# Rework of the input staging (x loads, forget columns, row squares, order of the value units) and of the split of the last output columns across engines

A Trainium2 kernel in raw Bass, reviewed for correctness before it was run.

## The reference

~~~python
import math
import jax, jax.numpy as jnp
from jax import lax
import numpy as np
D_MODEL = 1024
BATCH = 1
SEQ = 256
DEPTH = 1
HEAD_DIM = 64
FOX_HEADS = 8
MOBA_HEADS = 8
FOX_WIDTH = FOX_HEADS * HEAD_DIM
MOBA_WIDTH = MOBA_HEADS * HEAD_DIM
MIX_WIDTH = FOX_WIDTH + MOBA_WIDTH
IN_WIDTH = 4 * FOX_WIDTH + FOX_HEADS + 4 * MOBA_WIDTH
FOX_Q_BLOCK = 128
MOBA_BLOCK = 256
MOBA_TOPK = 3
MOBA_Q_CHUNK = 16
RMS_EPS = 1e-6
kernel_name = "hybrid_fox_moba_block"
def rms_norm(x, g):
    xf = x.astype(jnp.float32)
    y = xf * lax.rsqrt(jnp.mean(xf * xf, axis=-1, keepdims=True) + RMS_EPS)
    return (y * g.astype(jnp.float32)).astype(x.dtype)
def alibi_slopes(n_heads):
    return jnp.asarray(2.0 ** (-8.0 * np.arange(1, n_heads + 1) / n_heads), dtype=jnp.float32)
def split_heads(t, n_heads):
    b, s, _ = t.shape
    return t.reshape(b, s, n_heads, HEAD_DIM).transpose(0, 2, 1, 3)
def merge_heads(t):
    b, h, s, d = t.shape
    return t.transpose(0, 2, 1, 3).reshape(b, s, h * d)
def fox_attention(q, k, v, log_f):
    S = q.shape[2]
    F = jnp.cumsum(log_f, axis=-1)
    scale = HEAD_DIM ** -0.5
    outs = []
    for start in range(0, S, FOX_Q_BLOCK):
        end = start + FOX_Q_BLOCK
        qb = q[:, :, start:end]
        kb = k[:, :, :end]
        vb = v[:, :, :end]
        logits = jnp.einsum('bhtd,bhsd->bhts', qb, kb, preferred_element_type=jnp.float32) * scale
        logits = logits + F[:, :, start:end, None] - F[:, :, None, :end]
        t_pos = jnp.arange(start, end)[:, None]
        s_pos = jnp.arange(end)[None, :]
        logits = jnp.where(s_pos <= t_pos, logits, -jnp.inf)
        p = jax.nn.softmax(logits, axis=-1)
        outs.append(jnp.einsum('bhts,bhsd->bhtd', p.astype(v.dtype), vb))
    return jnp.concatenate(outs, axis=2)
def moba_attention(q, k, v, slopes):
    B, H, S, d = q.shape
    nb = -(-S // MOBA_BLOCK)
    pad = nb * MOBA_BLOCK - S
    kp = jnp.pad(k, ((0, 0), (0, 0), (0, pad), (0, 0)))
    vp = jnp.pad(v, ((0, 0), (0, 0), (0, pad), (0, 0)))
    kblk = kp.reshape(B, H, nb, MOBA_BLOCK, d)
    vblk = vp.reshape(B, H, nb, MOBA_BLOCK, d)
    kmean = jnp.mean(kblk.astype(jnp.float32), axis=3)
    n_sel = min(MOBA_TOPK, nb - 1)
    scale = HEAD_DIM ** -0.5
    n_chunks = S // MOBA_Q_CHUNK
    b_idx = jnp.arange(B)[:, None, None, None]
    h_idx = jnp.arange(H)[None, :, None, None]
    blk_ids = jnp.arange(nb)
    in_blk = jnp.arange(MOBA_BLOCK)
    def chunk_fn(c):
        start = c * MOBA_Q_CHUNK
        qc = lax.dynamic_slice_in_dim(q, start, MOBA_Q_CHUNK, axis=2)
        t_pos = start + jnp.arange(MOBA_Q_CHUNK)
        qblk = start // MOBA_BLOCK
        own_start = qblk * MOBA_BLOCK
        k_own = lax.dynamic_slice_in_dim(kp, own_start, MOBA_BLOCK, axis=2)
        v_own = lax.dynamic_slice_in_dim(vp, own_start, MOBA_BLOCK, axis=2)
        s_own = own_start + in_blk
        dist_own = (t_pos[:, None] - s_own[None, :]).astype(jnp.float32)
        lg_own = jnp.einsum('bhqd,bhkd->bhqk', qc, k_own, preferred_element_type=jnp.float32) * scale
        lg_own = lg_own - slopes[:, None, None] * dist_own
        lg_own = jnp.where(s_own[None, :] <= t_pos[:, None], lg_own, -jnp.inf)
        if n_sel == 0:
            p_own = jax.nn.softmax(lg_own, axis=-1)
            return jnp.einsum('bhqk,bhkd->bhqd', p_own.astype(v.dtype), v_own)
        gate = jnp.einsum('bhqd,bhnd->bhqn', qc.astype(jnp.float32), kmean)
        gate = jnp.where(blk_ids < qblk, gate, -jnp.inf)
        _, sel = lax.top_k(gate, n_sel)
        sel_valid = sel < qblk
        k_sel = kblk[b_idx, h_idx, sel]
        v_sel = vblk[b_idx, h_idx, sel]
        s_sel = sel[..., None] * MOBA_BLOCK + in_blk
        dist_sel = (t_pos[None, None, :, None, None] - s_sel).astype(jnp.float32)
        lg_sel = jnp.einsum('bhqd,bhqnkd->bhqnk', qc, k_sel, preferred_element_type=jnp.float32) * scale
        lg_sel = lg_sel - slopes[None, :, None, None, None] * dist_sel
        lg_sel = jnp.where(sel_valid[..., None], lg_sel, -jnp.inf)
        lg_sel = lg_sel.reshape(B, H, MOBA_Q_CHUNK, n_sel * MOBA_BLOCK)
        p = jax.nn.softmax(jnp.concatenate([lg_sel, lg_own], axis=-1), axis=-1).astype(v.dtype)
        p_sel = p[..., :n_sel * MOBA_BLOCK].reshape(B, H, MOBA_Q_CHUNK, n_sel, MOBA_BLOCK)
        p_own = p[..., n_sel * MOBA_BLOCK:]
        return (jnp.einsum('bhqnk,bhqnkd->bhqd', p_sel, v_sel)
                + jnp.einsum('bhqk,bhkd->bhqd', p_own, v_own))
    outs = lax.map(chunk_fn, jnp.arange(n_chunks))
    return outs.transpose(1, 2, 0, 3, 4).reshape(B, H, S, d)
def setup_inputs(seed: int = 0) -> dict:
    key = jax.random.key(seed)
    kx, k1, k2, k3, k4, k5 = jax.random.split(key, 6)
    x = jax.random.normal(kx, (BATCH, SEQ, D_MODEL), jnp.float32)
    norm_pre_g = 1.0 + 0.02 * jax.random.normal(k1, (DEPTH, D_MODEL), jnp.float32)
    w_in = jax.random.normal(k2, (DEPTH, D_MODEL, IN_WIDTH), jnp.float32) * D_MODEL ** -0.5
    fox_forget_b = jax.random.uniform(k3, (DEPTH, FOX_HEADS), jnp.float32, minval=1.0, maxval=5.0)
    w_out = jax.random.normal(k4, (DEPTH, MIX_WIDTH, D_MODEL), jnp.float32) * MIX_WIDTH ** -0.5
    norm_post_g = 1.0 + 0.02 * jax.random.normal(k5, (DEPTH, D_MODEL), jnp.float32)
    return {"x": x, "norm_pre_g": norm_pre_g, "w_in": w_in, "fox_forget_b": fox_forget_b,
            "w_out": w_out, "norm_post_g": norm_post_g}
def reference(x, norm_pre_g, w_in, fox_forget_b, w_out, norm_post_g):
    sizes = [FOX_WIDTH] * 4 + [FOX_HEADS] + [MOBA_WIDTH] * 4
    offsets = [int(o) for o in np.cumsum(sizes)[:-1]]
    slopes = alibi_slopes(MOBA_HEADS)
    for layer in range(DEPTH):
        h = rms_norm(x, norm_pre_g[layer])
        proj = jnp.einsum('bsd,de->bse', h, w_in[layer])
        q_a, k_a, v_a, g_a, f_a, q_b, k_b, v_b, g_b = jnp.split(proj, offsets, axis=-1)
        log_f = jax.nn.log_sigmoid((f_a + fox_forget_b[layer]).astype(jnp.float32))
        y_a = fox_attention(split_heads(q_a, FOX_HEADS), split_heads(k_a, FOX_HEADS),
                            split_heads(v_a, FOX_HEADS), log_f.transpose(0, 2, 1))
        y_a = merge_heads(y_a) * jax.nn.silu(g_a)
        y_b = moba_attention(split_heads(q_b, MOBA_HEADS), split_heads(k_b, MOBA_HEADS),
                             split_heads(v_b, MOBA_HEADS), slopes)
        y_b = merge_heads(y_b) * jax.nn.silu(g_b)
        y = jnp.einsum('bse,ed->bsd', jnp.concatenate([y_a, y_b], axis=-1), w_out[layer])
        x = x + rms_norm(y, norm_post_g[layer])
    return x
_drawn_inputs = setup_inputs
def setup_inputs(seed=0):
    import zlib
    import numpy as np
    out = dict(_drawn_inputs(seed))
    spreads = {}
    factors = {}
    for name, (base, spread) in spreads.items():
        noise = np.random.default_rng([zlib.crc32(name.encode()), seed]).standard_normal(out[name].shape)
        drawn = base * np.exp(spread * noise) if base else spread * noise
        out[name] = __import__('jax').numpy.asarray(drawn.astype(out[name].dtype))
    for name, factor in factors.items():
        out[name] = (out[name] * factor).astype(out[name].dtype)
    return out
~~~

## The kernel before

This version passed the check below.

Parts that the change does not touch are left out, as marked.

~~~python
from contextlib import ExitStack
import concourse.bass as bass
from concourse import mybir
F32 = mybir.dt.float32
F32R = mybir.dt.float32r
ALU = mybir.AluOpType
ACT = mybir.ActivationFunctionType
P = 128
SEQ = 256
D_MODEL = 1024
HEAD_DIM = 64
HEADS = 8
KT = D_MODEL // P
TT = SEQ // P
PAIRS = 2 * HEADS // 2
FOX_PAIRS = HEADS // 2
HALF = D_MODEL // 2
UNIT = 1024
V_UNITS = KT
V_WIDTH = D_MODEL + HEADS
V_PITCH = 1056
V_GROUPS = ((0, HALF), (HALF, HALF + SEQ), (HALF + SEQ, V_WIDTH))
PIECES = (((0, SEQ), (SEQ, HALF), (HALF, HALF + SEQ), (HALF + SEQ, V_WIDTH)), ((0, HALF), (HALF, V_WIDTH)))
PIECED = len(PIECES)
G_UNITS, QK_UNITS = PAIRS, 2 * PAIRS
UNITS = V_UNITS + G_UNITS + QK_UNITS
QK_0 = V_UNITS + G_UNITS
RING = 4
OUT_OWN = 4
EPS = 1e-6
SCALE = HEAD_DIM ** -0.5
MASKED = -1e32
PARTS = ("hi", "lo")
X_LOADS = ((0, 1), (1, 2), (2, 4), (4, 6), (6, 8))
WARM_UP = 12
N_CONST = 4
PASSES = ((0, 0), (0, 1), (1, 0))
V_PASSES = ((0, 0), (1, 0), (0, 1))
NB = P + SEQ
def hybrid_layer(nc, xt, x, g_pre, w_units, w_f, f_bias, w_out, g_post, out):
    ctx = ExitStack()
    def sb(name, shape, dt=F32):
        return ctx.enter_context(nc.sbuf_tensor(name, shape, dt))
    def sem(name):
        return ctx.enter_context(nc.semaphore(name))
    with ctx:
        x_t = sb("x_t", [P, KT, SEQ])
        xg = [sb(f"xg_{n}", [P, KT, SEQ], F32R) for n in PARTS]
        h32 = sb("h32", [P, KT, SEQ])
        h = [sb(f"h_{n}", [P, KT, SEQ], F32R) for n in PARTS]
        squares = sb("squares", [P, KT, SEQ])
        gpre_col = sb("gpre_col", [P, KT])
        gpost_row = sb("gpost_row", [P, D_MODEL])
        row_ssq = sb("row_ssq", [P, 72])
        raw = sb("raw", [P, RING, V_PITCH])
        w = [sb(f"w_{n}", [P, RING, V_PITCH], F32R) for n in PARTS]
        raw_out = sb("raw_out", [P, 2, UNIT])
        wo = [sb(f"wo_{n}", [P, OUT_OWN, D_MODEL], F32R) for n in PARTS]
        v = sb("v", [P, 2 * TT, D_MODEL], F32R)
        v_pair = sb("v_pair", [P, 2, 2 * TT, P], F32R)
        q_hi = sb("q_hi", [P, 2, SEQ], F32R)
        q_lo = sb("q_lo", [P, 2, SEQ], F32R)
# ... lines 63 to 95 left out
        decay_dram = nc.dram_tensor("decay_rows_scratch", (HEADS, SEQ), F32, kind="Internal").ap()
        bank = [ctx.enter_context(nc.psum_tensor(f"bank{b}", [P, HALF], F32)) for b in range(8)]
# ... lines 98 to 103 left out
        pv_ps = bank[6][:, :].rearrange("p (a n) -> p a n", a=2)
        out_groups = [(0, slice(0, HALF), bank[7][:, :]), (0, slice(HALF, D_MODEL), bank[0][:, :]),
                      (1, slice(0, HALF), bank[1][:, :]), (1, slice(HALF, HALF + SEQ), bank[2][:, 0:SEQ]),
                      (1, slice(HALF + SEQ, D_MODEL), bank[3][:, 0:SEQ])]
        head_rows = [slice(0, HEAD_DIM), slice(HEAD_DIM, P)]
        s_g_in, s_fb_in = sem("g_pre_in"), sem("f_bias_in")
        s_x_in = [sem(f"x_in{c}") for c in range(len(X_LOADS))]
        s_gpost_in, s_xnat_in = sem("gpost_in"), sem("x_nat_in")
        s_raw_in = [sem(f"raw_in{s}") for s in range(RING)]
        s_piece_in = [sem(f"first_piece_{c}_in") for c in range(3)]
        s_f_in = [sem(f"w_f_in{s}") for s in range(RING)]
        s_raw_out_in = [sem(f"raw_out_in{s}") for s in range(2)]
        s_vpair_in = [sem(f"v_pair_in{s}") for s in range(2)]
        s_hi, s_lo = sem("unit_hi"), sem("unit_lo")
        s_piece_hi, s_piece_lo = sem("unit_piece_hi"), sem("unit_piece_lo")
        s_used = sem("unit_used")
        s_ohi, s_olo = sem("out_unit_hi"), sem("out_unit_lo")
        s_pool, s_dve = sem("pool_chain"), sem("dve_chain")
        s_ones, s_const = sem("ones"), sem("constants")
        s_xghi, s_xglo = sem("xg_hi"), sem("xg_lo")
        s_table = sem("activation_table")
        s_xrows_in, s_ssq = sem("x_rows_in"), sem("row_squares")
        s_ms, s_root, s_rstd = sem("mean_square"), sem("root_ready"), sem("rstd_ready")
        s_diag, s_rbc, s_rrow = sem("diag_ready"), sem("rstd_broadcast"), sem("rrow_ready")
        s_fabs, s_fexp, s_fln = sem("f_abs"), sem("f_exp"), sem("f_ln")
        s_flog, s_ftr = sem("log_forget"), sem("log_forget_transposed")
        s_decay, s_decay_st, s_decay_in = sem("decay_rows"), sem("decay_stored"), sem("decay_in")
        s_h32, s_hhi, s_hlo = sem("h32_ready"), sem("h_hi"), sem("h_lo")
# ... lines 132 to 142 left out
        s_pv = sem("pv_ready")
        s_y, s_yhi, s_ylo = sem("y_ready"), sem("y_hi"), sem("y_lo")
        s_group = sem("out_group")
        s_osq, s_oms, s_oroot = sem("out_squares"), sem("out_mean_square"), sem("out_root")
        s_ypost, s_yscaled = sem("y_post_ready"), sem("y_post_scaled")
        s_fin = [[sem(f"fin_ready{t}{c}") for c in range(2)] for t in range(TT)]
        s_stored = sem("stored")
        block = ctx.enter_context(nc.Block())
        @block.sync
        def _(sp):
            def load_x(c):
                lo, hi = X_LOADS[c]
                sp.dma_start(x_t[:, lo:hi, :], xt[:, lo:hi, :]).then_inc(s_x_in[c], 16)
            def load_values(u, lo, hi, landed):
                part = slice(u % 2 * HALF + lo % HALF, u % 2 * HALF + (hi - 1) % HALF + 1)
                units = slice(lo // HALF * (V_UNITS // 2) + u // 2, V_UNITS, V_UNITS // 2)
                n = 1 if hi <= HALF else 2 - lo // HALF
                sp.dma_start(raw[:, u % RING, lo:hi].rearrange("p (a c) -> p a c", a=n),
                             w_units[units, :, part][0:n].rearrange("a p c -> p a c")).then_inc(landed, 16)
            def load_forget(u):
                sp.dma_start(raw[:, u % RING, D_MODEL:V_WIDTH], w_f[:, u, :]).then_inc(s_f_in[u % RING], 16)
            load_x(0)
            load_values(0, 0, SEQ, s_piece_in[0])
            load_values(0, SEQ, HALF, s_piece_in[1])
            load_values(0, HALF, D_MODEL, s_raw_in[0])
            load_forget(0)
            load_x(1)
            load_values(1, 0, HALF, s_piece_in[2])
            load_values(1, HALF, D_MODEL, s_raw_in[1])
            load_forget(1)
            for u in range(PIECED, RING):
                load_x(u)
                load_values(u, 0, D_MODEL, s_raw_in[u])
                load_forget(u)
            load_x(RING)
            def load_unit(r, s):
                sp.wait_ge(s_lo, r * RING + s + 1 - RING)
                sp.dma_start(raw[:, s, 0:UNIT], w_units[r * RING + s]).then_inc(s_raw_in[s], 16)
            for u in range(RING, V_UNITS):
                sp.wait_ge(s_lo, u + 1 - RING)
                load_values(u, 0, D_MODEL, s_raw_in[u % RING])
                load_forget(u)
                if u == RING:
                    sp.dma_start(x_rows, x).then_inc(s_xrows_in, 16)
                    sp.dma_start(fb_row[:, :], f_bias.rearrange("h o -> o h").to_broadcast((P, HEADS))).then_inc(s_fb_in, 16)
            for u in range(V_UNITS, QK_0 + RING):
                load_unit(u // RING, u % RING)
                j = (u - V_UNITS - 3) // 2
                if u % 2 and 0 <= j < OUT_OWN:
                    if j > 1:
                        sp.wait_ge(s_olo, j - 1)
                    sp.dma_start(raw_out[:, j % 2, :], w_out[j]).then_inc(s_raw_out_in[j % 2], 16)
            sp.dma_start(gpost_row[:, :], g_post[0:1, :].to_broadcast((P, D_MODEL))).then_inc(s_gpost_in, 16)
            for s in range(RING):
                load_unit(QK_0 // RING + 1, s)
            sp.wait_ge(s_vlo, len(V_GROUPS) * TT)
            for i in range(1, PAIRS + 1):
                if i > 2:
                    sp.wait_ge(s_pv, i - 2)
                sp.dma_start(v_pair[:, (i - 1) % 2, :, :].bitcast(F32),
                             v[:, :, (i - 1) * P:i * P].bitcast(F32)).then_inc(s_vpair_in[(i - 1) % 2], 16)
                for u in range(QK_0 + 6 + 2 * i, QK_0 + 8 + 2 * i):
                    if u < UNITS:
                        load_unit(u // RING, u % RING)
                    elif u < UNITS + RING:
                        sp.wait_ge(s_lo, u + 1 - RING)
                        sp.dma_start(raw[:, u % RING, 0:UNIT], w_out[OUT_OWN + u - UNITS]).then_inc(s_raw_in[u % RING], 16)
            sp.wait_ge(s_h32, KT)
            sp.dma_start(x_nat, x).then_inc(s_xnat_in, 16)
            for t, c in ((0, 0), (0, 1), (1, 0)):
                sp.wait_ge(s_fin[t][c], 1)
                sp.dma_start(out[t, :, c * HALF:(c + 1) * HALF],
                             x_nat[:, t, c * HALF:(c + 1) * HALF]).then_inc(s_stored, 16)
            sp.wait_ge(s_stored, 16 * 2 * TT)
        @block.gpsimd
        def _(pool):
            done = [0]
            def link(ins):
                done[0] += 1
                ins.then_inc(s_pool, 1)
                pool.wait_ge(s_pool, done[0])
            pool.memset(ones[:, :], 1.0).then_inc(s_ones, 1)
            link(pool.memset(ident[:, :], 0.0))
            pool.affine_select(out=ident[:, :], in_=ident[:, :], compare_op=ALU.not_equal, fill=1.0,
                               base=0, pattern=[[-1, P]], channel_multiplier=1).then_inc(s_const, 1)
            for part in k_wide:
                pool.memset(part[:, :, :].bitcast(F32), 0.0).then_inc(s_const, 1)
            pool.memset(ones_row, 1.0).then_inc(s_const, 1)
            pool.memset(causal[:, :], 0.0).then_inc(s_pool, 1)
            pool.iota(dist[:, 0:P], pattern=[[1, P]], base=0, channel_multiplier=-1,
                      allow_small_or_imprecise_dtypes=True).then_inc(s_pool, 1)
            pool.iota(dist[:, P:NB], pattern=[[1, SEQ]], base=-P, channel_multiplier=-1,
                      allow_small_or_imprecise_dtypes=True).then_inc(s_pool, 1)
            for n in range(HEADS):
                pool.memset(slope_col[:, n:n + 1], 2.0 ** (-8.0 * (n + 1) / HEADS) / SCALE).then_inc(s_pool, 1)
            done[0] += 3 + HEADS
            pool.wait_ge(s_pool, done[0])
            for m in (causal, dist):
                for lo, hi, base in ((0, P, 0), (P, NB, P)):
                    pool.affine_select(out=m[:, lo:hi], in_=m[:, lo:hi], compare_op=ALU.is_ge, fill=MASKED,
                                       base=base, pattern=[[-1, hi - lo]], channel_multiplier=1).then_inc(s_pool, 1)
                    done[0] += 1
            def fox_bias(i):
                for lo, hi in ((0, P), (P, NB)):
                    last = pool.tensor_tensor(bias[:, :, lo:hi], decay[:, bass.ds(2 * i, 2), 0:hi - lo],
                                              causal[:, lo:hi].unsqueeze(1).to_broadcast((P, 2, hi - lo)), ALU.add)
                    if lo == 0:
                        last.then_inc(s_bias, 1)
                last.then_inc(s_bias, 1)
            def moba_bias(i):
                for lo, hi in ((0, P), (P, NB)):
                    pool.tensor_tensor(bias[:, :, lo:hi],
                                       dist[:, lo:hi].unsqueeze(1).to_broadcast((P, 2, hi - lo)),
                                       slope_col[:, bass.ds(2 * i - HEADS, 2)].unsqueeze(2).to_broadcast((P, 2, hi - lo)),
                                       ALU.mult).then_inc(s_bias, 1)
            def norm_probs(i):
                pool.wait_ge(s_inv, i + 1)
                for t, (lo, hi) in enumerate(((0, P), (P, NB))):
                    pool.tensor_tensor(probs[:, :, lo:hi], probs[:, :, lo:hi],
                                       row_inv[:, t::2].unsqueeze(2).to_broadcast((P, 2, hi - lo)),
                                       ALU.mult).then_inc(s_norm, 1)
            def y_low(i):
                pool.wait_ge(s_yhi, i + 1)
# ... lines 266 to 286 left out
            pool.wait_ge(s_xnat_in, 16)
            pool.wait_ge(s_ypost, 2)
            pool.wait_ge(s_rstd, 2)
            pool.tensor_tensor(y_post[:, 0, HALF:], y_post[:, 0, HALF:], rstd[:, 0:1].to_broadcast((P, HALF)),
                               ALU.mult).then_inc(s_yscaled, 1)
            pool.wait_ge(s_yscaled, 1)
            pool.tensor_tensor(x_nat[:, 0, HALF:], x_nat[:, 0, HALF:], y_post[:, 0, HALF:], ALU.add).then_inc(s_fin[0][1], 1)
        @block.scalar
        def _(act):
            def unit_high(s, n, used=None, width=UNIT):
                act.wait_ge(s_raw_in[s], n)
                if width == V_WIDTH:
                    act.wait_ge(s_f_in[s], n)
                if used is not None:
                    act.wait_ge(s_used, used)
                nc.scalar.activation(w[0][:, s, 0:width], raw[:, s, 0:width], ACT.Copy).then_inc(s_hi, 1)
            def out_unit_high(j):
                act.wait_ge(s_raw_out_in[j % 2], 16 * (j // 2 + 1))
                nc.scalar.activation(wo[0][:, j, :], raw_out[:, j % 2, :], ACT.Copy).then_inc(s_ohi, 1)
            act.dma_start(gpre_col[:, :], g_pre).then_inc(s_g_in, 16)
            act.wait_ge(s_ones, 1)
            nc.scalar.activation(root[:, 0:1], ones[:, 0:1], ACT.Sqrt).then_inc(s_table, 1)
            act.wait_ge(s_g_in, 16)
            def row_squares(t):
                nc.scalar.activation(junk[:, t, :], x_rows[:, t, :], ACT.Square,
                                     accum_out=row_ssq[:, t:t + 1]).then_inc(s_ssq, 1)
            def x_high(j):
                nc.scalar.activation(xg[0][:, j, :], x_t[:, j, :], ACT.Copy,
                                     scale=gpre_col[:, j:j + 1]).then_inc(s_xghi, 1)
            for c, (lo, hi) in enumerate(X_LOADS):
                act.wait_ge(s_x_in[c], 16)
                for j in range(lo, hi):
                    x_high(j)
                if c < PIECED:
                    for lo, hi in PIECES[c]:
                        last = hi == V_WIDTH
                        act.wait_ge(s_raw_in[c] if lo >= HALF else s_piece_in[2 * c + lo // SEQ], 16)
                        if last:
                            act.wait_ge(s_f_in[c], 16)
                        nc.scalar.activation(w[0][:, c, lo:hi], raw[:, c, lo:hi],
                                             ACT.Copy).then_inc(s_hi if last else s_piece_hi, 1)
                elif c < RING:
                    unit_high(c, 16, width=V_WIDTH)
            unit_high(0, 32, 1, V_WIDTH)
            act.wait_ge(s_xrows_in, 16)
            row_squares(0)
            row_squares(1)
            unit_high(1, 32, 2, V_WIDTH)
            act.wait_ge(s_ms, 1)
            act.wait_ge(s_table, 1)
            nc.scalar.activation(root[:, :], ms[:, :], ACT.Sqrt).then_inc(s_root, 1)
            unit_high(2, 32, 3, V_WIDTH)
            act.preload_act_table_set("natural_log_exp_and_others")
            unit_high(3, 32, 4, V_WIDTH)
            unit_high(0, 48, 5)
            unit_high(1, 48, 6)
            def value_high(t, c):
                lo, hi = V_GROUPS[c][0], min(V_GROUPS[c][1], D_MODEL)
                nc.scalar.activation(v[:, t, lo:hi], v_banks[t][c][:, 0:hi - lo], ACT.Copy,
                                     scale=rstd[:, t:t + 1]).then_inc(s_vhi, 1)
            act.wait_ge(s_used, V_UNITS)
            act.wait_ge(s_rstd, 1)
            value_high(0, 0)
            value_high(0, 1)
            act.wait_ge(s_fabs, 1)
            nc.scalar.activation(forget[:, 1, :, :], forget[:, 1, :, :], ACT.Exp, scale=-1.0).then_inc(s_fexp, 1)
            act.wait_ge(s_fexp, 1)
            nc.scalar.activation(forget[:, 2, :, :], forget[:, 1, :, :], ACT.Ln, bias=1.0).then_inc(s_fln, 1)
            def gate_round(r):
                for s in range(RING):
# ... lines 357 to 360 left out
                    if r == V_UNITS // RING and s >= 2:
                        part = slice((s - 2) * KT // 2, (s - 1) * KT // 2)
                        act.wait_ge(s_h32, (s - 1) * KT // 2)
                        nc.scalar.activation(h[0][:, part, :], h32[:, part, :], ACT.Copy).then_inc(s_hhi, 1)
                    if r > V_UNITS // RING and s == 0:
                        act.wait_ge(s_decay, 1)
# ... lines 367 to 374 left out
            def probs_high(i):
                act.wait_ge(s_pt, i + 1)
                nc.scalar.activation(p_t0[0][:, :, :], pt0_ps, ACT.Copy).then_inc(s_pthi, 1)
                nc.scalar.activation(p_t1[0][:, :, :], pt1_ps, ACT.Copy).then_inc(s_pthi, 1)
            def exps(i):
                for a in range(2):
# ... lines 381 to 386 left out
            def y_high(i):
                act.wait_ge(s_y, 2 * i + 2)
                nc.scalar.activation(y[0][:, bass.ds(i, 1), :], y32[:, :].unsqueeze(1), ACT.Copy).then_inc(s_yhi, 1)
            def query_high(i, b):
                act.wait_ge(s_used, QK_0 + 1 + 2 * i)
                nc.scalar.activation(q_hi[:, b, :], bank[0][:, 0:SEQ], ACT.Copy).then_inc(s_qhi, 1)
            def key_high(i):
                act.wait_ge(s_used, QK_0 + 2 + 2 * i)
                for a, own in enumerate(head_rows):
                    nc.scalar.activation(k_wide[0][own, a, :], bank[1][own, 0:SEQ], ACT.Copy).then_inc(s_khi, 1)
            def gates_silu():
                act.wait_ge(s_gmul, PAIRS)
# ... lines 399 to 425 left out
            probs_high(PAIRS - 2)
            unit_high(3, 16 * (UNITS // RING + 1), UNITS)
            exps(PAIRS - 1)
            y_high(PAIRS - 2)
            probs_high(PAIRS - 1)
            y_high(PAIRS - 1)
            nc.scalar.activation(junk[:, 0, 0:1], rstd[:, 0:1], ACT.Sqrt).then_inc(s_table, 1)
            act.wait_ge(s_table, 2)
            for n, (t, cols, group) in enumerate(out_groups):
                act.wait_ge(s_group, n + 1)
                nc.scalar.activation(junk[:, t, cols], group, ACT.Square, accum_out=out_sq[:, n:n + 1]).then_inc(s_osq, 1)
                if cols.stop == D_MODEL:
                    act.wait_ge(s_oms, t + 1)
                    nc.scalar.activation(root[:, t:t + 1], ms[:, t:t + 1], ACT.Sqrt).then_inc(s_oroot, 1)
            act.wait_ge(s_fin[TT - 1][1], 1)
            act.dma_start(out[TT - 1, :, HALF:], x_nat[:, TT - 1, HALF:]).then_inc(s_stored, 16)
        @block.vector
        def _(dve):
            done = [0]
            def link(ins):
                done[0] += 1
                ins.then_inc(s_dve, 1)
                dve.wait_ge(s_dve, done[0])
            def unit_low(s, count, width=UNIT):
                dve.wait_ge(s_hi, count)
                nc.vector.tensor_tensor(w[1][:, s, 0:width], raw[:, s, 0:width], w[0][:, s, 0:width].bitcast(F32),
                                        ALU.subtract).then_inc(s_lo, 1)
            dve.wait_ge(s_g_in, 16)
            def x_low(j):
                dve.wait_ge(s_xghi, j + 1)
                nc.vector.scalar_tensor_tensor(out=xg[1][:, j, :], in0=x_t[:, j, :],
                                               scalar=gpre_col[:, j:j + 1], in1=xg[0][:, j, :].bitcast(F32),
                                               op0=ALU.mult, op1=ALU.subtract).then_inc(s_xglo, 1)
            for c, (lo, hi) in enumerate(X_LOADS):
                for j in range(lo, hi):
                    x_low(j)
                if c < PIECED:
                    for g, (lo, hi) in enumerate(PIECES[c]):
                        last = hi == V_WIDTH
                        dve.wait_ge(s_hi if last else s_piece_hi, c + 1 if last else 3 * c + g + 1)
                        nc.vector.tensor_tensor(w[1][:, c, lo:hi], raw[:, c, lo:hi], w[0][:, c, lo:hi].bitcast(F32),
                                                ALU.subtract).then_inc(s_lo if last else s_piece_lo, 1)
                elif c < RING:
                    unit_low(c, c + 1, V_WIDTH)
            unit_low(0, 5, V_WIDTH)
            unit_low(1, 6, V_WIDTH)
            dve.wait_ge(s_ssq, TT)
            nc.vector.tensor_scalar(ms[:, :], row_ssq[:, 0:TT], 1.0 / D_MODEL, EPS, ALU.mult, ALU.add).then_inc(s_ms, 1)
            dve.wait_ge(s_root, 1)
            inv, step = newton[:, 0, :], newton[:, 1, :]
            link(nc.vector.reciprocal(inv, root[:, :]))
            link(nc.vector.tensor_tensor(step, inv, inv, ALU.mult))
            link(nc.vector.tensor_tensor(step, step, ms[:, :], ALU.mult))
            link(nc.vector.tensor_scalar(step, step, -0.5, 1.5, ALU.mult, ALU.add))
            nc.vector.tensor_tensor(rstd[:, :], inv, step, ALU.mult).then_inc(s_rstd, 1)
            dve.wait_ge(s_rstd, 1)
            dve.wait_ge(s_const, N_CONST)
            for t in range(TT):
                nc.vector.tensor_scalar(diag[:, t, :], ident[:, :], rstd[:, t:t + 1], None, ALU.mult).then_inc(s_diag, 1)
            unit_low(2, 7, V_WIDTH)
            dve.wait_ge(s_rbc, 1)
            nc.vector.tensor_copy(rrow[:, :], rrow_ps[:, 0:SEQ]).then_inc(s_rrow, 1)
            unit_low(3, 8, V_WIDTH)
            dve.wait_ge(s_rrow, 1)
            def normed(j):
                nc.vector.scalar_tensor_tensor(out=h32[:, j, :], in0=x_t[:, j, :], scalar=gpre_col[:, j:j + 1],
                                               in1=rrow[:, :], op0=ALU.mult, op1=ALU.mult).then_inc(s_h32, 1)
            for j in range(KT // 2):
                normed(j)
            unit_low(0, 9)
            for j in range(KT // 2, KT):
                normed(j)
            unit_low(1, 10)
            def value_low(n, t, c):
                dve.wait_ge(s_vhi, n)
                lo, hi = V_GROUPS[c][0], min(V_GROUPS[c][1], D_MODEL)
                nc.vector.scalar_tensor_tensor(out=v[:, TT + t, lo:hi], in0=v_banks[t][c][:, 0:hi - lo],
                                               scalar=rstd[:, t:t + 1], in1=v[:, t, lo:hi].bitcast(F32),
                                               op0=ALU.mult, op1=ALU.subtract).then_inc(s_vlo, 1)
            z, size, soft, neg = (forget[:, n, :, :] for n in range(4))
            dve.wait_ge(s_used, V_UNITS)
            dve.wait_ge(s_fb_in, 16)
            for t in range(TT):
                last = nc.vector.scalar_tensor_tensor(out=z[:, t, :], in0=v_banks[t][2][:, SEQ:SEQ + HEADS],
# ... lines 510 to 518 left out
            nc.vector.scalar_tensor_tensor(out=soft, in0=soft, scalar=1.0 / SCALE, in1=neg,
                                           op0=ALU.mult, op1=ALU.subtract).then_inc(s_flog, 1)
            def out_unit_low(j):
                dve.wait_ge(s_ohi, j + 1)
                nc.vector.tensor_tensor(wo[1][:, j, :], raw_out[:, j % 2, :], wo[0][:, j, :].bitcast(F32),
                                        ALU.subtract).then_inc(s_olo, 1)
            def gate_round(r):
                for s in range(RING):
# ... lines 527 to 529 left out
                    nc.vector.tensor_tensor(gate[:, u - V_UNITS, :], bank[s % 2][:, 0:SEQ], rrow[:, :],
                                            ALU.mult).then_inc(s_gmul, 1)
                    if r == V_UNITS // RING and s < 2:
                        value_low(2 * s + 3, s, 2)
                        value_low(2 * s + 4, 1, s)
                    if r > V_UNITS // RING and s == 0:
                        dve.wait_ge(s_ftr, 1)
                        nc.vector.tensor_tensor_scan(decay_row, ones_row, f_ps[0:HEADS, 0:SEQ], 0.0,
                                                     ALU.mult, ALU.add).then_inc(s_decay, 1)
                    if r > V_UNITS // RING and s % 2 == 0:
                        dve.wait_ge(s_hhi, s // 2 + 1)
# ... lines 541 to 575 left out
            def gated(i):
                dve.wait_ge(s_pv, i + 1)
                for a in range(2):
                    rows = slice(a * HEAD_DIM, (a + 1) * HEAD_DIM)
                    nc.vector.tensor_tensor(y32[rows, :].unsqueeze(1), pv_ps[rows, a:a + 1, :],
                                            gate[rows, bass.ds(i, 1), :], ALU.mult).then_inc(s_y, 1)
            def attend(i, b, first=0):
                unit_low((2 * b + 2) % RING, QK_0 + 3 + 2 * i)
# ... lines 584 to 615 left out
            row_logits(PAIRS - 1, 1)
            unit_low(3, UNITS + 4)
            row_inverses(PAIRS - 1)
            dve.wait_ge(s_ylo, PAIRS - 2)
# ... lines 620 to 622 left out
            gated(PAIRS - 1)
            dve.wait_ge(s_gpost_in, 16)
            dve.wait_ge(s_xnat_in, 16)
            def times_g(n):
                t, cols, group = out_groups[n]
                dve.wait_ge(s_osq, n + 1)
                nc.vector.tensor_tensor(y_post[:, t, cols], group, gpost_row[:, cols], ALU.mult).then_inc(s_ypost, 1)
            def out_rstd(t, groups):
                r, a, m = newton[:, 0, t:t + 1], newton[:, 1, t:t + 1], ms[:, t:t + 1]
                for n in groups:
                    dve.wait_ge(s_osq, n + 1)
                    if n == groups[0]:
                        ins = nc.vector.tensor_scalar(m, out_sq[:, n:n + 1], 1.0 / D_MODEL, EPS, ALU.mult, ALU.add)
                    else:
                        ins = nc.vector.scalar_tensor_tensor(out=m, in0=out_sq[:, n:n + 1], scalar=1.0 / D_MODEL,
                                                             in1=m, op0=ALU.mult, op1=ALU.add)
                    if n != groups[-1]:
                        link(ins)
                ins.then_inc(s_oms, 1)
                times_g(groups[-1])
                dve.wait_ge(s_oms, t + 1)
                link(nc.vector.tensor_scalar(a, m, -0.5, None, ALU.mult))
                dve.wait_ge(s_oroot, t + 1)
                link(nc.vector.reciprocal(r, root[:, t:t + 1]))
                link(nc.vector.scalar_tensor_tensor(out=a, in0=r, scalar=a, in1=r, op0=ALU.mult, op1=ALU.mult))
                nc.vector.scalar_tensor_tensor(out=rstd[:, t:t + 1], in0=a, scalar=1.5, in1=r, op0=ALU.add,
                                               op1=ALU.mult).then_inc(s_rstd, 1)
                dve.wait_ge(s_rstd, t + 2)
            def residual(t, c, groups):
                dve.wait_ge(s_ypost, groups)
                cols = slice(c * HALF, (c + 1) * HALF)
                nc.vector.scalar_tensor_tensor(out=x_nat[:, t, cols], in0=y_post[:, t, cols], scalar=rstd[:, t:t + 1],
                                               in1=x_nat[:, t, cols], op0=ALU.mult, op1=ALU.add).then_inc(s_fin[t][c], 1)
            times_g(0)
            out_rstd(0, (0, 1))
            times_g(2)
            residual(0, 0, 1)
            times_g(3)
            out_rstd(1, (2, 3, 4))
            residual(1, 0, 3)
            residual(1, 1, 5)
        @block.tensor
        def _(pe):
            def products(dst, stationary, moving, count):
                n = 0
                for j in range(count):
                    for a, b in PASSES:
                        n += 1
                        last = nc.tensor.matmul(dst, stationary(a, j), moving(b, j), start=n == 1,
                                                stop=n == count * len(PASSES))
                return last
            def value_part(u, n, lo, hi):
                a, b = V_PASSES[n]
                c = (lo >= HALF) + (lo >= HALF + SEQ)
                first = V_GROUPS[c][0]
                for t in range(TT):
                    last = nc.tensor.matmul(v_banks[t][c][:, lo - first:hi - first], xg[a][:, u, t * P:(t + 1) * P],
                                            w[b][:, u % RING, lo:hi],
# ... lines 681 to 683 left out
            def pieced_unit(u):
                pe.wait_ge(s_xghi, u + 1)
                for g, (lo, hi) in enumerate(PIECES[u]):
                    last = hi == V_WIDTH
                    done = u + 1 if last else 3 * u + g + 1
                    parts = [(max(lo, a), min(hi, b)) for a, b in V_GROUPS if a < hi and b > lo]
                    pe.wait_ge(s_hi if last else s_piece_hi, done)
                    for a, b in parts:
                        value_part(u, 0, a, b)
                    if g == 0:
                        pe.wait_ge(s_xglo, u + 1)
                    for a, b in parts:
                        value_part(u, 1, a, b)
                    pe.wait_ge(s_lo if last else s_piece_lo, done)
                    for a, b in parts:
                        ins = value_part(u, 2, a, b)
                ins.then_inc(s_used, 1)
            def value_unit(u):
                pe.wait_ge(s_xghi, u + 1)
                pe.wait_ge(s_hi, u + 1)
# ... lines 704 to 706 left out
                for lo, hi in V_GROUPS:
                    value_part(u, 1, lo, hi)
                pe.wait_ge(s_lo, u + 1)
                for lo, hi in V_GROUPS:
                    ins = value_part(u, 2, lo, hi)
                ins.then_inc(s_used, 1)
            pe.wait_ge(s_ones, 1)
            for n in range(WARM_UP):
                nc.tensor.matmul(warm_ps[:, 0:P], ones[:, :], ones[:, :], start=True, stop=True)
            for u in range(PIECED):
                pieced_unit(u)
            for u in range(PIECED, 6):
                value_unit(u)
            pe.wait_ge(s_diag, TT)
            for t in range(TT):
                last = nc.tensor.matmul(rrow_ps[:, t * P:(t + 1) * P], ones[:, :], diag[:, t, :], start=True, stop=True)
            last.then_inc(s_rbc, 1)
            for u in range(6, V_UNITS):
                value_unit(u)
            def column_unit(dst, s, x_parts):
                last = products(dst[:, 0:SEQ], lambda a, j: w[a][:, s, j * P:(j + 1) * P],
                                lambda b, j: x_parts[b][:, j, :], KT)
                last.then_inc(s_used, 1)
            def gate_unit(s, u):
                pe.wait_ge(s_lo, u + 1)
                column_unit(bank[s % 2], s, xg)
            pe.wait_ge(s_rrow, 1)
            for s in range(RING):
                if s >= 2:
                    pe.wait_ge(s_gmul, s - 1)
                gate_unit(s, V_UNITS + s)
            pe.wait_ge(s_flog, 1)
            pe.wait_ge(s_vlo, 1)
            for t in range(TT):
                last = nc.tensor.transpose(f_ps[0:HEADS, t * P:(t + 1) * P], forget[:, 2, t, :], ident[:, :])
            last.then_inc(s_ftr, 1)
            with pe.Fori(V_UNITS // RING + 1, QK_0 // RING) as r:
                for s in range(RING):
                    pe.wait_ge(s_gmul, r * RING + s - V_UNITS - 1)
                    gate_unit(s, r * RING + s)
            def scores(i, b):
# ... lines 748 to 772 left out
            def query(i, b):
                pe.wait_ge(s_lo, QK_0 + 1 + 2 * i)
                column_unit(bank[0], 2 * b, h)
            def key(i, b):
                pe.wait_ge(s_lo, QK_0 + 2 + 2 * i)
                column_unit(bank[1], 2 * b + 1, h)
            pe.wait_ge(s_hlo, 2)
# ... lines 780 to 820 left out
            out_part(1, range(0, 2))
            pe.wait_ge(s_lo, UNITS + 2)
            pe.wait_ge(s_ylo, PAIRS - 2)
            out_part(0, range(4, 6))
# ... lines 825 to 834 left out
            out_part(4, range(0, 4))
            pe.wait_ge(s_lo, UNITS + 4)
            pe.wait_ge(s_ylo, PAIRS)
            for g, first in enumerate((6, 6, 4, 4, 4)):
                out_part(g, range(first, PAIRS)).then_inc(s_group, 1)
def kernel(**inputs):
# ... lines 841 to 872 left out
    aps = {n: nc.dram_tensor("in_" + n, a.shape, mybir.dt.from_np(a.dtype), kind="ExternalInput").ap()
           for n, a in arrays.items()}
    aps["out"] = nc.dram_tensor("out_0", (TT, P, D_MODEL), F32, kind="ExternalOutput").ap()
# ... lines 876 to 879 left out
~~~

## The change

The change shortens both ends of the kernel. At the start, x arrives in finer loads, the forget-gate weights come in one DMA and GpSimd copies them into the ring slots, and the x rows for the mean square are loaded and squared in two halves between the value units. At the end, the last half row of the second token tile is divided: VectorE keeps group 3 in PSUM and finishes columns 512 to 767, while ScalarE scales and GpSimd adds columns 768 to 1023. The two quarters are then stored from two queues.

~~~diff
--- before.py
+++ after.py
@@ -30,10 +30,10 @@
 EPS = 1e-6
 SCALE = HEAD_DIM ** -0.5
 MASKED = -1e32
 PARTS = ("hi", "lo")
-X_LOADS = ((0, 1), (1, 2), (2, 4), (4, 6), (6, 8))
-WARM_UP = 12
+X_LOADS = ((0, 1), (1, 2), (2, 3), (3, 4), (4, 6), (6, 8))
+WARM_UP = 9
 N_CONST = 4
 PASSES = ((0, 0), (0, 1), (1, 0))
 V_PASSES = ((0, 0), (1, 0), (0, 1))
 NB = P + SEQ
@@ -50,9 +50,10 @@
         h = [sb(f"h_{n}", [P, KT, SEQ], F32R) for n in PARTS]
         squares = sb("squares", [P, KT, SEQ])
         gpre_col = sb("gpre_col", [P, KT])
         gpost_row = sb("gpost_row", [P, D_MODEL])
-        row_ssq = sb("row_ssq", [P, 72])
+        wf = sb("wf", [P, KT, HEADS])
+        row_ssq = sb("row_ssq", [P, HEADS])
         raw = sb("raw", [P, RING, V_PITCH])
         w = [sb(f"w_{n}", [P, RING, V_PITCH], F32R) for n in PARTS]
         raw_out = sb("raw_out", [P, 2, UNIT])
         wo = [sb(f"wo_{n}", [P, OUT_OWN, D_MODEL], F32R) for n in PARTS]
@@ -110,9 +111,9 @@
         s_x_in = [sem(f"x_in{c}") for c in range(len(X_LOADS))]
         s_gpost_in, s_xnat_in = sem("gpost_in"), sem("x_nat_in")
         s_raw_in = [sem(f"raw_in{s}") for s in range(RING)]
         s_piece_in = [sem(f"first_piece_{c}_in") for c in range(3)]
-        s_f_in = [sem(f"w_f_in{s}") for s in range(RING)]
+        s_wf_in, s_wf = sem("w_f_in"), sem("forget_columns")
         s_raw_out_in = [sem(f"raw_out_in{s}") for s in range(2)]
         s_vpair_in = [sem(f"v_pair_in{s}") for s in range(2)]
         s_hi, s_lo = sem("unit_hi"), sem("unit_lo")
         s_piece_hi, s_piece_lo = sem("unit_piece_hi"), sem("unit_piece_lo")
@@ -121,9 +122,9 @@
         s_pool, s_dve = sem("pool_chain"), sem("dve_chain")
         s_ones, s_const = sem("ones"), sem("constants")
         s_xghi, s_xglo = sem("xg_hi"), sem("xg_lo")
         s_table = sem("activation_table")
-        s_xrows_in, s_ssq = sem("x_rows_in"), sem("row_squares")
+        s_xrows_in, s_ssq = [sem(f"x_rows_in{t}") for t in range(TT)], sem("row_squares")
         s_ms, s_root, s_rstd = sem("mean_square"), sem("root_ready"), sem("rstd_ready")
         s_diag, s_rbc, s_rrow = sem("diag_ready"), sem("rstd_broadcast"), sem("rrow_ready")
         s_fabs, s_fexp, s_fln = sem("f_abs"), sem("f_exp"), sem("f_ln")
         s_flog, s_ftr = sem("log_forget"), sem("log_forget_transposed")
@@ -145,8 +146,9 @@
         s_group = sem("out_group")
         s_osq, s_oms, s_oroot = sem("out_squares"), sem("out_mean_square"), sem("out_root")
         s_ypost, s_yscaled = sem("y_post_ready"), sem("y_post_scaled")
         s_fin = [[sem(f"fin_ready{t}{c}") for c in range(2)] for t in range(TT)]
+        s_yscaled_last, s_last = sem("last_columns_scaled"), sem("fin_last_columns")
         s_stored = sem("stored")
         block = ctx.enter_context(nc.Block())
         @block.sync
         def _(sp):
@@ -158,34 +160,30 @@
                 units = slice(lo // HALF * (V_UNITS // 2) + u // 2, V_UNITS, V_UNITS // 2)
                 n = 1 if hi <= HALF else 2 - lo // HALF
                 sp.dma_start(raw[:, u % RING, lo:hi].rearrange("p (a c) -> p a c", a=n),
                              w_units[units, :, part][0:n].rearrange("a p c -> p a c")).then_inc(landed, 16)
-            def load_forget(u):
-                sp.dma_start(raw[:, u % RING, D_MODEL:V_WIDTH], w_f[:, u, :]).then_inc(s_f_in[u % RING], 16)
             load_x(0)
             load_values(0, 0, SEQ, s_piece_in[0])
             load_values(0, SEQ, HALF, s_piece_in[1])
             load_values(0, HALF, D_MODEL, s_raw_in[0])
-            load_forget(0)
             load_x(1)
             load_values(1, 0, HALF, s_piece_in[2])
             load_values(1, HALF, D_MODEL, s_raw_in[1])
-            load_forget(1)
             for u in range(PIECED, RING):
                 load_x(u)
                 load_values(u, 0, D_MODEL, s_raw_in[u])
-                load_forget(u)
-            load_x(RING)
             def load_unit(r, s):
                 sp.wait_ge(s_lo, r * RING + s + 1 - RING)
                 sp.dma_start(raw[:, s, 0:UNIT], w_units[r * RING + s]).then_inc(s_raw_in[s], 16)
             for u in range(RING, V_UNITS):
+                if u < len(X_LOADS):
+                    load_x(u)
+                else:
+                    t = u - len(X_LOADS)
+                    sp.dma_start(x_rows[:, t, :], x[:, t, :]).then_inc(s_xrows_in[t], 16)
                 sp.wait_ge(s_lo, u + 1 - RING)
                 load_values(u, 0, D_MODEL, s_raw_in[u % RING])
-                load_forget(u)
-                if u == RING:
-                    sp.dma_start(x_rows, x).then_inc(s_xrows_in, 16)
-                    sp.dma_start(fb_row[:, :], f_bias.rearrange("h o -> o h").to_broadcast((P, HEADS))).then_inc(s_fb_in, 16)
+            sp.dma_start(fb_row[:, :], f_bias.rearrange("h o -> o h").to_broadcast((P, HEADS))).then_inc(s_fb_in, 16)
             for u in range(V_UNITS, QK_0 + RING):
                 load_unit(u // RING, u % RING)
                 j = (u - V_UNITS - 3) // 2
                 if u % 2 and 0 <= j < OUT_OWN:
@@ -212,23 +210,32 @@
             for t, c in ((0, 0), (0, 1), (1, 0)):
                 sp.wait_ge(s_fin[t][c], 1)
                 sp.dma_start(out[t, :, c * HALF:(c + 1) * HALF],
                              x_nat[:, t, c * HALF:(c + 1) * HALF]).then_inc(s_stored, 16)
-            sp.wait_ge(s_stored, 16 * 2 * TT)
+            sp.wait_ge(s_last, 1)
+            sp.dma_start(out[1, :, HALF + SEQ:], x_nat[:, 1, HALF + SEQ:]).then_inc(s_stored, 16)
+            sp.wait_ge(s_stored, 16 * (2 * TT + 1))
         @block.gpsimd
         def _(pool):
             done = [0]
             def link(ins):
                 done[0] += 1
                 ins.then_inc(s_pool, 1)
                 pool.wait_ge(s_pool, done[0])
+            def forget_columns(u):
+                if u >= RING:
+                    pool.wait_ge(s_lo, u + 1 - RING)
+                pool.tensor_copy(raw[:, u % RING, D_MODEL:V_WIDTH], wf[:, u, :]).then_inc(s_wf, 1)
             pool.memset(ones[:, :], 1.0).then_inc(s_ones, 1)
             link(pool.memset(ident[:, :], 0.0))
             pool.affine_select(out=ident[:, :], in_=ident[:, :], compare_op=ALU.not_equal, fill=1.0,
                                base=0, pattern=[[-1, P]], channel_multiplier=1).then_inc(s_const, 1)
             for part in k_wide:
                 pool.memset(part[:, :, :].bitcast(F32), 0.0).then_inc(s_const, 1)
             pool.memset(ones_row, 1.0).then_inc(s_const, 1)
+            pool.wait_ge(s_wf_in, 16)
+            for u in range(RING):
+                forget_columns(u)
             pool.memset(causal[:, :], 0.0).then_inc(s_pool, 1)
             pool.iota(dist[:, 0:P], pattern=[[1, P]], base=0, channel_multiplier=-1,
                       allow_small_or_imprecise_dtypes=True).then_inc(s_pool, 1)
             pool.iota(dist[:, P:NB], pattern=[[1, SEQ]], base=-P, channel_multiplier=-1,
@@ -241,8 +248,10 @@
                 for lo, hi, base in ((0, P, 0), (P, NB, P)):
                     pool.affine_select(out=m[:, lo:hi], in_=m[:, lo:hi], compare_op=ALU.is_ge, fill=MASKED,
                                        base=base, pattern=[[-1, hi - lo]], channel_multiplier=1).then_inc(s_pool, 1)
                     done[0] += 1
+            for u in range(RING, V_UNITS):
+                forget_columns(u)
             def fox_bias(i):
                 for lo, hi in ((0, P), (P, NB)):
                     last = pool.tensor_tensor(bias[:, :, lo:hi], decay[:, bass.ds(2 * i, 2), 0:hi - lo],
                                               causal[:, lo:hi].unsqueeze(1).to_broadcast((P, 2, hi - lo)), ALU.add)
@@ -290,21 +299,25 @@
             pool.tensor_tensor(y_post[:, 0, HALF:], y_post[:, 0, HALF:], rstd[:, 0:1].to_broadcast((P, HALF)),
                                ALU.mult).then_inc(s_yscaled, 1)
             pool.wait_ge(s_yscaled, 1)
             pool.tensor_tensor(x_nat[:, 0, HALF:], x_nat[:, 0, HALF:], y_post[:, 0, HALF:], ALU.add).then_inc(s_fin[0][1], 1)
+            pool.wait_ge(s_yscaled_last, 1)
+            pool.tensor_tensor(x_nat[:, 1, HALF + SEQ:], x_nat[:, 1, HALF + SEQ:], y_post[:, 1, HALF + SEQ:],
+                               ALU.add).then_inc(s_last, 1)
         @block.scalar
         def _(act):
             def unit_high(s, n, used=None, width=UNIT):
                 act.wait_ge(s_raw_in[s], n)
                 if width == V_WIDTH:
-                    act.wait_ge(s_f_in[s], n)
+                    act.wait_ge(s_wf, (n // 16 - 1) * RING + s + 1)
                 if used is not None:
                     act.wait_ge(s_used, used)
                 nc.scalar.activation(w[0][:, s, 0:width], raw[:, s, 0:width], ACT.Copy).then_inc(s_hi, 1)
             def out_unit_high(j):
                 act.wait_ge(s_raw_out_in[j % 2], 16 * (j // 2 + 1))
                 nc.scalar.activation(wo[0][:, j, :], raw_out[:, j % 2, :], ACT.Copy).then_inc(s_ohi, 1)
             act.dma_start(gpre_col[:, :], g_pre).then_inc(s_g_in, 16)
+            act.dma_start(wf[:, :, :], w_f).then_inc(s_wf_in, 16)
             act.wait_ge(s_ones, 1)
             nc.scalar.activation(root[:, 0:1], ones[:, 0:1], ACT.Sqrt).then_inc(s_table, 1)
             act.wait_ge(s_g_in, 16)
             def row_squares(t):
@@ -321,22 +334,23 @@
                     for lo, hi in PIECES[c]:
                         last = hi == V_WIDTH
                         act.wait_ge(s_raw_in[c] if lo >= HALF else s_piece_in[2 * c + lo // SEQ], 16)
                         if last:
-                            act.wait_ge(s_f_in[c], 16)
+                            act.wait_ge(s_wf, c + 1)
                         nc.scalar.activation(w[0][:, c, lo:hi], raw[:, c, lo:hi],
                                              ACT.Copy).then_inc(s_hi if last else s_piece_hi, 1)
                 elif c < RING:
                     unit_high(c, 16, width=V_WIDTH)
-            unit_high(0, 32, 1, V_WIDTH)
-            act.wait_ge(s_xrows_in, 16)
+                else:
+                    unit_high(c % RING, 32, c + 1 - RING, V_WIDTH)
+            act.wait_ge(s_xrows_in[0], 16)
             row_squares(0)
+            unit_high(2, 32, 3, V_WIDTH)
+            act.wait_ge(s_xrows_in[1], 16)
             row_squares(1)
-            unit_high(1, 32, 2, V_WIDTH)
             act.wait_ge(s_ms, 1)
             act.wait_ge(s_table, 1)
             nc.scalar.activation(root[:, :], ms[:, :], ACT.Sqrt).then_inc(s_root, 1)
-            unit_high(2, 32, 3, V_WIDTH)
             act.preload_act_table_set("natural_log_exp_and_others")
             unit_high(3, 32, 4, V_WIDTH)
             unit_high(0, 48, 5)
             unit_high(1, 48, 6)
@@ -436,10 +450,14 @@
                 nc.scalar.activation(junk[:, t, cols], group, ACT.Square, accum_out=out_sq[:, n:n + 1]).then_inc(s_osq, 1)
                 if cols.stop == D_MODEL:
                     act.wait_ge(s_oms, t + 1)
                     nc.scalar.activation(root[:, t:t + 1], ms[:, t:t + 1], ACT.Sqrt).then_inc(s_oroot, 1)
-            act.wait_ge(s_fin[TT - 1][1], 1)
-            act.dma_start(out[TT - 1, :, HALF:], x_nat[:, TT - 1, HALF:]).then_inc(s_stored, 16)
+            act.wait_ge(s_ypost, len(out_groups))
+            act.wait_ge(s_rstd, TT + 1)
+            nc.scalar.activation(y_post[:, 1, HALF + SEQ:], y_post[:, 1, HALF + SEQ:], ACT.Copy,
+                                 scale=rstd[:, 1:2]).then_inc(s_yscaled_last, 1)
+            act.wait_ge(s_fin[1][1], 1)
+            act.dma_start(out[1, :, HALF:HALF + SEQ], x_nat[:, 1, HALF:HALF + SEQ]).then_inc(s_stored, 16)
         @block.vector
         def _(dve):
             done = [0]
             def link(ins):
@@ -464,12 +482,11 @@
                         last = hi == V_WIDTH
                         dve.wait_ge(s_hi if last else s_piece_hi, c + 1 if last else 3 * c + g + 1)
                         nc.vector.tensor_tensor(w[1][:, c, lo:hi], raw[:, c, lo:hi], w[0][:, c, lo:hi].bitcast(F32),
                                                 ALU.subtract).then_inc(s_lo if last else s_piece_lo, 1)
-                elif c < RING:
-                    unit_low(c, c + 1, V_WIDTH)
-            unit_low(0, 5, V_WIDTH)
-            unit_low(1, 6, V_WIDTH)
+                else:
+                    unit_low(c % RING, c + 1, V_WIDTH)
+            unit_low(2, 7, V_WIDTH)
             dve.wait_ge(s_ssq, TT)
             nc.vector.tensor_scalar(ms[:, :], row_ssq[:, 0:TT], 1.0 / D_MODEL, EPS, ALU.mult, ALU.add).then_inc(s_ms, 1)
             dve.wait_ge(s_root, 1)
             inv, step = newton[:, 0, :], newton[:, 1, :]
@@ -481,12 +498,11 @@
             dve.wait_ge(s_rstd, 1)
             dve.wait_ge(s_const, N_CONST)
             for t in range(TT):
                 nc.vector.tensor_scalar(diag[:, t, :], ident[:, :], rstd[:, t:t + 1], None, ALU.mult).then_inc(s_diag, 1)
-            unit_low(2, 7, V_WIDTH)
+            unit_low(3, 8, V_WIDTH)
             dve.wait_ge(s_rbc, 1)
             nc.vector.tensor_copy(rrow[:, :], rrow_ps[:, 0:SEQ]).then_inc(s_rrow, 1)
-            unit_low(3, 8, V_WIDTH)
             dve.wait_ge(s_rrow, 1)
             def normed(j):
                 nc.vector.scalar_tensor_tensor(out=h32[:, j, :], in0=x_t[:, j, :], scalar=gpre_col[:, j:j + 1],
                                                in1=rrow[:, :], op0=ALU.mult, op1=ALU.mult).then_inc(s_h32, 1)
@@ -625,9 +641,10 @@
             dve.wait_ge(s_xnat_in, 16)
             def times_g(n):
                 t, cols, group = out_groups[n]
                 dve.wait_ge(s_osq, n + 1)
-                nc.vector.tensor_tensor(y_post[:, t, cols], group, gpost_row[:, cols], ALU.mult).then_inc(s_ypost, 1)
+                kept = group if n == 3 else y_post[:, t, cols]
+                nc.vector.tensor_tensor(kept, group, gpost_row[:, cols], ALU.mult).then_inc(s_ypost, 1)
             def out_rstd(t, groups):
                 r, a, m = newton[:, 0, t:t + 1], newton[:, 1, t:t + 1], ms[:, t:t + 1]
                 for n in groups:
                     dve.wait_ge(s_osq, n + 1)
@@ -649,19 +666,20 @@
                                                op1=ALU.mult).then_inc(s_rstd, 1)
                 dve.wait_ge(s_rstd, t + 2)
             def residual(t, c, groups):
                 dve.wait_ge(s_ypost, groups)
-                cols = slice(c * HALF, (c + 1) * HALF)
-                nc.vector.scalar_tensor_tensor(out=x_nat[:, t, cols], in0=y_post[:, t, cols], scalar=rstd[:, t:t + 1],
+                cols = out_groups[groups - 1][1]
+                kept = out_groups[3][2] if groups == 4 else y_post[:, t, cols]
+                nc.vector.scalar_tensor_tensor(out=x_nat[:, t, cols], in0=kept, scalar=rstd[:, t:t + 1],
                                                in1=x_nat[:, t, cols], op0=ALU.mult, op1=ALU.add).then_inc(s_fin[t][c], 1)
             times_g(0)
             out_rstd(0, (0, 1))
             times_g(2)
             residual(0, 0, 1)
             times_g(3)
             out_rstd(1, (2, 3, 4))
             residual(1, 0, 3)
-            residual(1, 1, 5)
+            residual(1, 1, 4)
         @block.tensor
         def _(pe):
             def products(dst, stationary, moving, count):
                 n = 0
@@ -714,16 +732,15 @@
             for n in range(WARM_UP):
                 nc.tensor.matmul(warm_ps[:, 0:P], ones[:, :], ones[:, :], start=True, stop=True)
             for u in range(PIECED):
                 pieced_unit(u)
-            for u in range(PIECED, 6):
+            for u in range(PIECED, 7):
                 value_unit(u)
             pe.wait_ge(s_diag, TT)
             for t in range(TT):
                 last = nc.tensor.matmul(rrow_ps[:, t * P:(t + 1) * P], ones[:, :], diag[:, t, :], start=True, stop=True)
             last.then_inc(s_rbc, 1)
-            for u in range(6, V_UNITS):
-                value_unit(u)
+            value_unit(7)
             def column_unit(dst, s, x_parts):
                 last = products(dst[:, 0:SEQ], lambda a, j: w[a][:, s, j * P:(j + 1) * P],
                                 lambda b, j: x_parts[b][:, j, :], KT)
                 last.then_inc(s_used, 1)
~~~

## The check

The check is the build for the chip, then a run in the instruction-level simulator with its race detector on. The run must end, and the outputs must be finite and agree with the reference within bounds. The ways it can end:

A. it passes
B. a data race: two accesses to the same memory (SBUF, PSUM or DRAM) that nothing orders, a PSUM bank conflict among them
C. a semaphore race: a wait that different increments can meet, or an increment or clear that is not ordered with a wait and can change what the wait sees
D. deadlock or hang: instructions wait on each other for ever, whether the build finds the cycle, the simulator stops, or the run times out
E. NaN or inf turns up in an output or on the way
F. wrong values: finite, but they differ from the reference by more than the check allows
G. a read of memory that was never written or still holds another tile's data, or an access out of bounds
H. the build refuses the kernel: no space, an operand or instruction that the hardware rules do not allow, or a check of the builder such as low-precision accumulation
I. the chip stops the program with an error

## The review, before the run

**Forget columns in `raw`.** Columns 1024:1032 now have one writer, `pool.tensor_copy(raw[:, u % RING, D_MODEL:V_WIDTH], wf[:, u, :])`. Value and unit DMAs stop at column 1024.
- The copy follows `pool.wait_ge(s_wf_in, 16)`.
- For units 4 to 7, `pool.wait_ge(s_lo, u + 1 - RING)` holds it until VectorE has finished unit u-4. VectorE itself waited on ScalarE's read through `s_hi`, so both readers are done. For pieced units 0 and 1, `s_lo` comes from the last piece, the one covering these columns.
- ScalarE waits `s_wf` at 1, 2, 3, 4 and then at `(n // 16 - 1) * RING + s + 1` = 5, 6, 7, 8. GpSimd produces eight increments in that order.

**Deadlock at the start.**
- ScalarE runs units 0 to 3, then 4 after x_high(4,5), 5 after x_high(6,7), row_squares(0), unit 6, row_squares(1), the root, unit 7.
- VectorE runs lows 1 to 7, then `s_ssq`, the mean square, Newton, diag, low 8, `s_rbc`.
- PE runs units 0 to 6, the broadcast, unit 7. Unit 6 needs `s_lo` >= 7, which precedes the `s_ssq` wait. Low 8 needs `s_hi` = 8, which ScalarE reaches after the root and without `s_rbc`.
- SP issues load_x(5) after `s_lo` >= 1, x row 0 after >= 2 and x row 1 after >= 3. None of those needs the data behind it.
- GpSimd's four `s_const` increments precede its first new wait. No cycle remains.

**Slot reuse in `w` and `raw`.** `unit_high(c % RING, 32, c + 1 - RING, V_WIDTH)` waits `s_used` at 1 and 2; the explicit calls wait 3 and 4. SP reloads `raw` only after `s_lo` >= u-3. These are the same thresholds as before.

**x loads and x rows.** Six ranges cover 0 to 8 once, with six semaphores. Each half of `x_rows` has its own semaphore and is loaded later than before, still ahead of all work that depends on the mean square.

**Moved `fb_row` load.** It now follows the value units. VectorE still waits `s_fb_in` before using it, and SP's earlier waits do not depend on it.

**PSUM group kept in place.** `kept = group if n == 3` makes VectorE overwrite bank 2, columns 0:256.
- `s_osq` >= 4 means PE has closed the group and ScalarE's Square has read it. PE and ScalarE then work on bank 3.
- The output is fp32 with one PSUM tensor input. The Trainium skill's "PSUM — Partial Sum Buffer" requires 4-byte writes and permits at most one PSUM tensor input; both hold.
- `residual(1, 1, 4)` waits `s_ypost` >= 4 and reads the same AP.

**Index change in `residual`.** `out_groups[groups - 1][1]` gives 0:512, 0:512 and 512:768 for groups 1, 3 and 4. The token tile matches each time.

**Last quarter.** ScalarE waits `s_ypost` >= 5 and `s_rstd` >= 3. The third `s_rstd` increment is the one for tile 1. GpSimd waits `s_yscaled_last`, having already waited `s_xnat_in`, and writes x_nat columns 768:1024, disjoint from VectorE's 512:768. SP stores after `s_last`, ScalarE after `s_fin[1][1]`.

**Store count.** SP issues 3 + 1 stores and ScalarE 1. Five times 16 is 80, which equals `16 * (2 * TT + 1)`. The five ranges cover `out` without overlap.

**Space.** `row_ssq` falls from 72 to 8 columns and `wf` takes 64, so the total is unchanged. Semaphores grow by two.

**Numerics.** The final products keep fp32 and the same factors. `ACT.Copy` with a per-partition scale is already used for `xg`. Nine warm-up matmuls instead of twelve affect timing only.

**Least trusted place.** `row_ssq = sb("row_ssq", [P, HEADS])`: the visible uses touch columns 0 and 1, but a view in the omitted declarations reaching past column 8 would no longer build. The exact 64 + 8 split reads as padding reassigned. Second is the in-place bank 2 write, closed by `s_osq` and `s_ypost`.

Chances: A 90%, B 3%, C 1%, D 1%, E 0.5%, F 1%, G 1%, H 2%, I 0.5%.

Forecast: A

## The result

The version passed the check. It also gave the right result on a Trainium2 chip.

## Why

**Result.** The check passed and a Trainium2 chip gave the right result. No version with a piece taken out is shown, so the slips below are read from the code and not run.

**Order around the mean square.** The change moved unit 6 on three engines together, ScalarE, VectorE and PE.
- VectorE now does `unit_low(2, 7, V_WIDTH)`, then waits `s_ssq`, then writes `ms` and increments `s_ms`.
- ScalarE does `unit_high(2, 32, 3, V_WIDTH)` before `act.wait_ge(s_ms, 1)`.
- Had ScalarE kept unit 6 after the root, its code order would be the `s_ms` wait, then that activation. VectorE would stand at `s_hi` >= 7 in front of the `s_ms` increment, and ScalarE at `s_ms` in front of the seventh `s_hi`. Both would wait for ever.
- Unit 7 stays on the other side for both. ScalarE does it after the root, and VectorE does `unit_low(3, 8, V_WIDTH)` after the diagonals.
- PE fits this order: unit 6 needs `s_lo` >= 7, which comes before the `s_ssq` wait. `value_unit(7)` needs `s_lo` >= 8, which VectorE now reaches without waiting for `s_rbc`.

**Forget columns.** A DMA once filled `raw[:, u % RING, D_MODEL:V_WIDTH]`; GpSimd does it now.
- The first four copies follow `pool.wait_ge(s_wf_in, 16)`.
- The next four follow `pool.wait_ge(s_lo, u + 1 - RING)`, that is 1, 2, 3 and 4. VectorE has then read the old columns, and it had waited for ScalarE's read through `s_hi`.
- ScalarE's thresholds are 1 to 4 and then `(n // 16 - 1) * RING + s + 1`, that is 5 to 8. `s_wf` is one counter over all slots, so the old per-slot 16 and 32 would never be reached by eight single increments.
- The copies count on `s_wf` only. GpSimd's `done[0]` bookkeeping on `s_pool` is unchanged, although the copies stand in the middle of it.

**Group 3 kept in PSUM.** `kept = group if n == 3 else y_post[:, t, cols]` writes over bank 2.
- `dve.wait_ge(s_osq, n + 1)` is 4 here. PE has closed the group and ScalarE's Square has read it. Their next work on groups is in bank 3.
- `residual(1, 1, 4)` reads the product back after `dve.wait_ge(s_ypost, groups)`. The wait is on VectorE's own increment: by the Trainium skill's "VectorE: DVE Perf Modes", the pipeline flush does not make a same-engine read after write safe. That page also measured that one intervening VectorE operation removes the stale read, and several stand between these two.

**The last quarter.** ScalarE scales `y_post[:, 1, HALF + SEQ:]` after `act.wait_ge(s_ypost, len(out_groups))` and `act.wait_ge(s_rstd, TT + 1)`.
- `s_ypost` reaches 5 with `times_g(4)`, the writer of those columns.
- `s_rstd` reaches 1 for the input norm, 2 for tile 0 and 3 for tile 1. A wait for 2 would have let ScalarE read `rstd[:, 1:2]` while it could still hold the input norm's value.
- `residual` takes its columns from `out_groups[groups - 1][1]`, so the argument 4 means 512:768. With the old 5, VectorE would have worked on 768:1024 against ScalarE and GpSimd, and nothing would have finished 512:768.

**Stores.** Four stores became five, and `16 * (2 * TT + 1)` is 80. The old 64 could have been met before the last store had landed.

**Not settled.** The memory behind `x_rows`, `junk` and `rrow_ps` is declared in lines left out. That nothing clashes there rests on the check and the chip run, not on the code shown. Whether the change is faster is not shown.

## On a chip

A PSUM bank conflict is among the races that the check looks for. On a chip, when two engines meet in one PSUM bank and quadrant, the hardware does not stall but raises an error and data is spoiled; the in-place write of bank 2 and its read back are the new accesses that need an order. This rests on the Trainium skill's "PSUM — Partial Sum Buffer". Here the run on the chip came out right; the timing is not shown.

## The review in hindsight

The forecast was right. The step that decided it was the trace of ScalarE, VectorE, PE, SP and GpSimd in code order through units 4 to 7, with the remark that `s_lo` >= 7 "precedes the `s_ssq` wait" and that ScalarE reaches `s_hi` = 8 "after the root and without `s_rbc`".

The trace has both orders that matter: ScalarE's unit 6 before the root, and VectorE's "lows 1 to 7" before the mean square. It does not draw the consequence that VectorE's order makes ScalarE's move of unit 6 obligatory.

The PSUM paragraph closes the bank 2 write by `s_osq` and the read back by `s_ypost`, which is right. It does not say that the second wait orders an engine against itself. The counts for `s_wf`, `s_rstd` and the stores were worked out with numbers and hold.

## What to carry to other kernels

When work is moved across a wait on one engine, write the new order of every engine that makes or uses its semaphores, and check that none waits for something standing behind its own wait on another. When several per-slot semaphores become one counter, recompute every threshold and check that the increments come in one fixed order, as GpSimd's do here; DMAs in flight together on one semaphore give no such order. When a result's last part is divided among engines, check that each column range has one finisher and that the final store count equals the number of stores times 16. Where VectorE writes a value and reads it back itself, check what orders the two; the pipeline flush alone does not.
